# A change to a kernel

A Trainium2 kernel in raw Bass. Each change is traced through the code before it is run; then its result is given, and at the end why.

## The inputs

From the reference program:

~~~python
D_MODEL = 1024
BATCH = 1
SEQ = 128
DEPTH = 1
DEC_BATCH = 1
DEC_SEQ = 512
PAST_LEN = 128
GRID_W = 64
EPS = 1e-6
POOL_WIDTH = 256
POOL_GROUPS = 4
POOL_WINDOWS = (2, 4, 8, 16)
HYENA_WIDTH = 256
HYENA_BANDS = 16
HYENA_EMB = 1 + 2 * HYENA_BANDS
HYENA_FFN = 64
SCONV_WIDTH = 256
NA_HEADS = 8
NA_HEAD_DIM = 64
NA_WIDTH = NA_HEADS * NA_HEAD_DIM
NA_ROWS = 8
NA_COLS = 16
QBLK_COLS = 16
KBLK_COLS = 32
CTX_QBLK = 128
N_BRANCH = 4
IN_WIDTH = POOL_WIDTH + 3 * HYENA_WIDTH + 3 * SCONV_WIDTH + 3 * NA_WIDTH
MOE_GROUPS = 4
MOE_EXPERTS_PER_GROUP = 8
MOE_TOP_K = 2
MOE_D_FF = 256
kernel_name = 'hybrid_dit_step'
~~~

The reference program's inputs, by name, type and shape:

~~~text
x_prompt: float32 [1, 128, 1024]
x_sample: float32 [1, 512, 1024]
cache_k: float32 [1, 1, 128, 8, 64]
cache_v: float32 [1, 1, 128, 8, 64]
c: float32 [1, 1024]
c_ctx: float32 [1024]
w_ada: float32 [1, 1024, 6144]
b_ada: float32 [1, 6144]
norm_mix: float32 [1, 1024]
w_in: float32 [1, 1024, 3328]
w_gate: float32 [1, 1024, 4096]
b_gate: float32 [1, 4096]
pool_w: float32 [1, 4, 64, 64]
pool_scale: float32 [1, 256]
hyena_conv: float32 [1, 3, 768]
hyena_f1: float32 [1, 33, 64]
hyena_fb1: float32 [1, 64]
hyena_f2: float32 [1, 64, 64]
hyena_fb2: float32 [1, 64]
hyena_f3: float32 [1, 64, 256]
hyena_freq: float32 [1, 64]
hyena_decay: float32 [1, 256]
hyena_bias: float32 [1, 256]
sconv_w: float32 [1, 3, 256]
na_rpb: float32 [1, 8, 15, 31]
w_br_a: float32 [1, 256, 1024]
w_br_b: float32 [1, 256, 1024]
w_br_c: float32 [1, 256, 1024]
w_br_d: float32 [1, 512, 1024]
w_out: float32 [1, 1024, 1024]
norm_ffn: float32 [1, 1024]
w_route_group: float32 [1, 1024, 4]
b_route_group: float32 [1, 4]
w_route_exp: float32 [1, 4, 1024, 8]
b_route_exp: float32 [1, 4, 8]
w_e_gate: float32 [1, 4, 8, 1024, 256]
w_e_up: float32 [1, 4, 8, 1024, 256]
w_e_down: float32 [1, 4, 8, 256, 1024]
norm_final: float32 [1024]
~~~

## The kernel

This version passes the check below. Parts that the changes do not touch are left out, as marked.

~~~python
from contextlib import ExitStack
import numpy as np
import concourse.bass as bass
from concourse import mybir
F32 = mybir.dt.float32
U32 = mybir.dt.uint32
I32 = mybir.dt.int32
ALU = mybir.AluOpType
ACT = mybir.ActivationFunctionType
AX = mybir.AxisListType
P = 128
D = 1024
KD = D // P
TC, TL = 128, 512
T = TC + TL
NT = T // P
GRID_W = 64
HEADS, HD = 8, 64
NG, NE, FF = 4, 8, 256
EXPERTS = NG * NE
# ... lines 21 to 23 left out
PAD = 8
# ... lines 25 to 29 left out
RPB_PAD = 64
# ... lines 31 to 34 left out
TAB = 640
CHUNK = [[(64, 128, 1), (0, 64, 4)], [(0, 128, 1), (128, 128, 2)], [(0, 128, 2), (128, 128, 3)],
         [(0, 128, 3), (128, 64, 5)]]
CAP = 64
HD2 = D // 2
BLOCKS = -(-T // CAP)
LIST = BLOCKS * CAP
NPAIR = 2 * T
NOV = 20
FIXED, WIDE, PAIRED = 2, 8, 12
LONE = EXPERTS - PAIRED
HALFCAP = CAP // 2
# ... lines 47 to 71 left out
def pair(t):
    return [("p", t), ("pm", t), ("pn", t), ("p", t + 1)]
def layout(items):
    at, out = 0, {}
    for name, n in items:
        out[name] = (at, at + n)
        at += n
# ... lines 79 to 85 stand in the diff
             ("hyena_bias", 2), ("hyena_conv", 18), ("sconv_w", 6), ("fb1", 1), ("fb2", 1), ("freq", 1)])
def constants():
    f = np.float32
    blob = np.zeros((P, CB["_"][1]), f)
    def put(name, v):
        blob[:v.shape[0], CB[name][0]:CB[name][1]] = v
# ... lines 92 to 94 left out
    put("before", i[:, None] < i[None, :])
    dist = np.concatenate([np.abs(np.arange(TC) - TC // 2) / (TC / 2), np.abs(np.arange(TL) - TL // 2) / (TL / 2)])
    put("negdist", -dist.reshape(NT, P).T)
    put("gid", np.tile(np.arange(NG) - 64.0, (P, 1)))
# ... lines 99 to 104 stand in the diff
    for s, L in enumerate((TC, TL)):
        for side in range(2):
            t = np.arange(PAD) + side * (L - PAD)
            w = win[:, :, None]
            cnt = np.clip(t - w // 2 + w, 0, L) - np.clip(t - w // 2, 0, L)
# ... lines 110 to 116 left out
    put("place", np.tile(np.arange(2 * CAP), (P, 1)))
# ... lines 118 to 146 left out
    lists = np.full((EXPERTS, LIST), 2.0 * NPAIR, f)
# ... lines 148 to 154 left out
HALVES = {3 * i + h: (4 + i, h) for i in range(8) for h in range(2)}
def make_steps():
# ... lines 157 to 164 left out
    for b in range(len(BRANCHES)):
        for dj in range(KD):
# ... lines 167 to 176 left out
            if n == 0:
                s += [("ckT",)]
            s += [("br", b, dj)]
# ... lines 180 to 195 stand in the diff
assert len(AT) == len(STEPS)
def loads_of(step):
    k = step[0]
# ... lines 199 to 204 left out
    if k == "gate":
        n = step[1] * KD + step[2]
        early = [("ada",) + HALVES[n]] if n in HALVES else []
        return early + [("gate", step[1], step[2] // 2)]
    if k == "part":
# ... lines 210 to 216 stand in the diff
SLOTF = 2048
LAST = {}
for _s in STEPS:
# ... lines 220 to 235 left out
def build(nc, I, O):
    with ExitStack() as ctx:
        def sb(name, n, parts=P, dt=F32):
            return ctx.enter_context(nc.sbuf_tensor(name, [parts, n], dt))
        def sem(name):
            return ctx.enter_context(nc.semaphore(name))
        cb = sb("constants", CB["_"][1])
        colv = sb("colv", CV["_"][1])
# ... lines 244 to 250 stand in the diff
        a1 = small[:, 38:54].rearrange("p (k m) -> p k m", k=2)
        RA = sb("hT_region", KD * T)
        RR = sb("ring_region", (RING + HELD) * SLOTF)
        RY = sb("mixer_region", 6 * T)
        RQ = sb("qkv_region", 12 * T)
        RP = sb("padded_region", 8 * WPAD)
        RD = sb("dft_region", 8 * NBL + 2 * NBC + 6 * TL + 2 * TC)
        RB = sb("bias_region", 1792)
        RH = sb("hyena_region", 8800)
        def c_(name, parts=P):
            return cb[0:parts, CB[name][0]:CB[name][1]]
# ... lines 262 to 264 left out
        hT = RA[:, :].rearrange("p (k t) -> p k t", k=KD)
# ... lines 266 to 273 left out
        x1 = RQ[:, 4 * T:12 * T].rearrange("p (t d) -> p t d", t=NT)
# ... lines 275 to 291 left out
        merged = RD[:, 0:KD * T].rearrange("p (k t) -> p k t", k=KD)
# ... lines 293 to 301 left out
        bias = [RB[:, TAB * h:TAB * (h + 1)] if h < 2 else RH[:, TAB * (h - 2):TAB * (h - 1)] for h in range(HEADS)]
        hb = 6 * TAB
# ... lines 304 to 316 left out
        rowb = RH[:, 0:8 * D].rearrange("p (i d) -> p i d", i=8)
        h2row = RY[:, 0:2 * D].rearrange("p (i d) -> p i d", i=2)
        junk = RY[:, 2 * D:3 * D]
        pwb = ctx.enter_context(nc.sbuf_tensor("pool_w_blocks", [P, 2, P], F32))
        wA = small[:, 0:5]
# ... lines 322 to 327 stand in the diff
            nonlocal b0
# ... lines 329 to 339 stand in the diff
        fl5 = take(2 * BLOCKS)
        ovs = take(NOV * BLOCKS)
        ovr = take(2 * NOV + 1)
        ovi = sb("further_lists", 2 * NOV + 1)
        cnt = take(2)
        idx = [RB[:, EXPERTS * b:EXPERTS * (b + 1)] for b in range(2)]
        idxo = RB[:, 64:66]
# ... lines 347 to 352 stand in the diff
        keys = RB[0:EXPERTS, 768:800]
        kcol, rank, narrow, paired, opening = (RB[0:EXPERTS, 800 + i:801 + i] for i in range(5))
        expert_ids = RB[0:1, 832:864]
        cum = RB[:, 864:1056].rearrange("p (t e) -> p t e", e=EXPERTS)
        atplace = RP[:, 3 * D:3 * D + 2 * NT * 2 * CAP].rearrange("p (n j) -> p n j", j=2 * CAP)
# ... lines 358 to 397 left out
        psum_full = [sem(f"psum_full{i}") for i in range(4)]
        psum_free = [sem(f"psum_free{i}") for i in range(4)]
        ring_full = [sem(f"ring_full{i}") for i in range(RING + HELD)]
# ... lines 401 to 406 stand in the diff
        win_in, val_out, val_in = sem("window_in"), sem("values_out"), sem("values_in")
        h2_out = [sem(f"h2_out{i}") for i in range(2)]
        bias_in = [sem(f"bias_in{i}") for i in range(2)]
        x_again, kv_out, y_out = sem("x_again"), sem("kv_out"), sem("y_out")
        dve_own, act_own, pool_own = sem("dve_own"), sem("act_own"), sem("pool_own")
        (vec_done, scT_done, ssq_done, rms_done, xn_done, mod1_done, modulated, ident_in, rows_cleared, sin_in, sin_out, env_done, filt_done,
         abs_done, conv_done, u_done, hs_done, ysp_done, ya_pooled, yb_done, yc_done, padded_read, bias_ready01,
         bias_ready, exp_in, exp_out, merged_add, orow_done, mod_done, x1_done, ssq2_done, rms2_done,
         h2a_done, h2_done, gexp_in, gexp_out, mask_done, slots_done, flags_done, sel_done, list_ready) = (
            sem(n) for n in ("vec_done", "scT_done", "ssq_done", "rms_done", "xn_done", "mod1_done", "modulated", "ident_in", "rows_cleared", "sin_in",
# ... lines 417 to 421 left out
        def ps(step):
            return pair_ps[AT[step] % 4]
        def computed(eng, step):
            eng.wait_ge(psum_full[AT[step] % 4], AT[step] // 4 + 1)
        def drained(eng, step):
            eng.wait_ge(psum_free[AT[step] % 4], AT[step] // 4 + 1)
        def frees(ins, step):
            ins.then_inc(psum_free[AT[step] % 4], 1)
        def loaded(eng, name):
            slot, nth, _ = PLACE[name]
            eng.wait_ge(ring_full[slot], 16 * nth)
            return ring[slot]
        class Own:
            def __init__(self, eng, s):
                self.eng, self.s, self.n = eng, s, 0
            def put(self, ins):
                self.n += 1
                ins.then_inc(self.s, 1)
            def wait(self):
                self.eng.wait_ge(self.s, self.n)
            def link(self, ins):
                self.put(ins)
                self.wait()
# ... lines 445 to 484 left out
        def _(sp):
# ... lines 486 to 490 left out
            for name, _ in LOADS:
                at_slot, _, reader = PLACE[name]
# ... lines 493 to 511 left out
                if name == ("branch", 3, 1):
                    computed(sp, ("O", 4 * NT - 1))
                    sp.wait_ge(kv_out, 32)
                    sp.dma_start(x1[:, 0, :], I["x_prompt"][0]).then_inc(x_again, 16)
# ... lines 516 to 526 left out
            def load_down(e, s, done):
                for f in range(2):
                    src = wd[e][:, f, :] if isinstance(e, int) else wd[bass.ds(e, 1)].rearrange("a p k n -> (a p) k n")[:, f, :]
                    sp.dma_start(wsets[s][2][f], src).then_inc(done, 16)
# ... lines 531 to 537 stand in the diff
            sp.wait_ge(h2_done, NT)
            def expert_at(pos):
                return sp.value_load(expert_ids[0:1, pos:pos + 1].bitcast(I32), min_val=0, max_val=EXPERTS - 1)
            sp.wait_ge(ids_ready, 1)
# ... lines 542 to 544 left out
            before = None
            for pos in range(SETS, EXPERTS):
                e = expert_at(pos)
                sp.wait_ge(gu_full, END[pos - SETS] + 1)
                load_up(e, pos % SETS, w_full[pos % SETS])
                if pos > SETS:
                    sp.wait_ge(dn_full, END[pos - 1 - SETS] + 1)
                    load_down(before, (pos - 1) % SETS, wd_full[(pos - 1) % SETS])
                before = e
            sp.wait_ge(dn_full, END[EXPERTS - 1 - SETS] + 1)
            load_down(before, (EXPERTS - 1) % SETS, wd_full[(EXPERTS - 1) % SETS])
            n = n_further(sp)
            sp.wait_ge(dn_full, NBLK)
# ... lines 558 to 575 left out
        def _(pool):
            own = Own(pool, pool_own)
# ... lines 578 to 671 left out
            def router_weights():
                pool.dma_start(wroute[:, :, 0:NG], I["w_route_group"][0].rearrange("(k p) n -> p k n", p=P)
                               ).then_inc(route_in, 16)
                for g in range(NG):
                    pool.dma_start(wroute[:, :, NG + NE * g:NG + NE * (g + 1)],
                                   I["w_route_exp"][0, g].rearrange("(k p) n -> p k n", p=P)).then_inc(route_in, 16)
                pool.dma_start(rbias[:, 0:NG], I["b_route_group"][0].partition_broadcast(P)).then_inc(route_in, 16)
                pool.dma_start(rbias[:, NG:36], I["b_route_exp"][0].rearrange("g e -> (g e)").partition_broadcast(P)
                               ).then_inc(route_in, 16)
            for b in range(1, 4):
# ... lines 682 to 684 left out
                for dj in range(KD):
                    drained(pool, ("br", b, dj))
                    pool.tensor_tensor(merged[:, dj, :], merged[:, dj, :], gtmp, ALU.add).then_inc(merged_add, 1)
            for t in range(NT):
                k = 0 if t == 0 else 1
                pool.wait_ge(h2a_done, t + 1)
                if t == 0:
                    pool.wait_ge(rows_in, 128)
                pool.tensor_tensor(h2row[:, t % 2, :], h2row[:, t % 2, :], rowb[:, 6 + k, :], ALU.add
                                   ).then_inc(h2_done, 1)
                pool.wait_ge(h2_done, t + 1)
                for s in range(2):
# ... lines 697 to 704 stand in the diff
                pool.indirect_dma_start(xg[b], None, hid_rows, bass.IndirectOffsetOnAxis(ap=idx_ap, axis=0),
                                        bounds_check=2 * NPAIR - 1, oob_is_err=False).then_inc(xg_full[b], 16)
            def scatter(b, idx_ap):
                pool.indirect_dma_start(out_rows, bass.IndirectOffsetOnAxis(ap=idx_ap, axis=0), yg[b], None,
                                        bounds_check=2 * NPAIR - 1, oob_is_err=False).then_inc(y_sent[b], 16)
# ... lines 710 to 715 left out
            drained(pool, ("perm",))
# ... lines 717 to 761 left out
        def _(act):
            own = Own(act, act_own)
            act.dma_start(vrows[1][0:8, :], I["c_ctx"].rearrange("(r c) -> r c", c=P)).then_inc(cond_in, 16)
            act.dma_start(vrows[1][8:16, :], I["c"][0].rearrange("(r c) -> r c", c=P)).then_inc(cond_in, 16)
            def squares():
                act.wait_ge(x_in, 32)
                for t in range(NT):
                    own.put(act.activation(RA[:, D * t:D * (t + 1)], xrow[:, t, :], ACT.Square,
                                           accum_out=ssq[:, t:t + 1]))
# ... lines 771 to 786 left out
            for st in STEPS:
# ... lines 788 to 833 left out
                elif k == "pw":
                    computed(act, st)
                    j = st[1]
                    frees(act.activation(yT[:, j, :], ps(st)[:, W0:1024], ACT.Copy,
                                         scale=v_("pool_scale")[:, j:j + 1]), st)
# ... lines 839 to 848 left out
                elif k == "S":
# ... lines 850 to 853 left out
                    act.activation(s_sb[:, m % 2, 0:w], s_sb[:, m % 2, 0:w], ACT.Exp,
                                   bias=negmax[:, m % 2:m % 2 + 1], accum_out=expsum[:, m % 2:m % 2 + 1]
# ... lines 856 to 869 left out
                elif k == "gate":
                    b, dj = st[1:]
# ... lines 872 to 875 left out
                    if n >= 2:
                        drained(act, ("br", (n - 2) // KD, (n - 2) % KD))
# ... lines 878 to 895 stand in the diff
            def turned(n, u):
                act.wait_ge(xT_full, n + 1)
                if not isinstance(n, int) or n >= 2:
                    act.wait_ge(gu_full, n - 1)
                act.activation(xgT[u].rearrange("p k h b -> p (k h b)"), MX[u], ACT.Copy).then_inc(xT_free, 1)
# ... lines 901 to 927 left out
        def _(dve):
            own = Own(dve, dve_own)
            link, put = own.link, own.put
            ts, tt, stt = dve.tensor_scalar, dve.tensor_tensor, dve.scalar_tensor_tensor
# ... lines 932 to 986 left out
            def pool_mixer(j):
# ... lines 988 to 992 left out
                half = slice(64, P)
# ... lines 994 to 1020 left out
            def spread(t, h, a, b):
# ... lines 1022 to 1024 left out
                to, columns = pieces[-1]
                own.wait()
                return tt(to, columns(a), columns(b), ALU.add)
            def combine(st):
# ... lines 1029 to 1041 left out
                elif k == "pn":
                    drained(dve, ("pm", t))
                    put(spread(t, 1, right, y))
                    put(spread(t + 1, 1, left, y))
                    frees(tt(s, left, s, ALU.add), st)
                else:
# ... lines 1048 to 1053 stand in the diff
                re, im = ps(st)[0:m, 0:256], ps(st)[0:m, 512:768]
                hr, hi = hsp[0:m, 0, :], hsp[0:m, 1, :]
                t4 = [tsp[0:m, i, :] for i in range(4)]
# ... lines 1057 to 1161 left out
            for st in STEPS:
# ... lines 1163 to 1220 left out
                elif k == "p" and st[1] - 1 in PAIRS:
# ... lines 1222 to 1227 left out
                    elif t == 0:
# ... lines 1229 to 1233 left out
                        dve.memset(small[:, 54:55], 0.0).then_inc(padded_read, 1)
                elif k == "v" and st[1] == 0:
# ... lines 1236 to 1238 left out
                    tt(T4, B21, T2, ALU.subtract).then_inc(input_sums, 1)
# ... lines 1240 to 1244 left out
                elif k == "gate":
                    n = st[1] * KD + st[2]
                    if n in HALVES:
# ... lines 1248 to 1253 stand in the diff
                    drained(dve, ("part", 11, 1))
                    for kind in range(2):
                        put(dve.tensor_copy(mv[:, kind, :], col(5, kind)))
                        put(dve.tensor_copy(mv[:, 2 + kind, :], col(2, kind)))
                        put(stt(mv[:, 4 + kind, :], col(4, kind), 1.0, v_("norm_ffn"), ALU.add, ALU.mult))
                        put(dve.tensor_copy(mv[:, 6 + kind, :], col(3, kind)))
                    own.wait()
# ... lines 1261 to 1335 stand in the diff
                    frees(tt(fl5[0:32, 0:nb], ps(st)[0:32, 0:1].to_broadcast([32, nb]), c_("thr", 32), ALU.is_gt), st)
                    own.wait()
# ... lines 1338 to 1383 stand in the diff
                    frees(ins, st)
                elif k == "perm":
                    computed(dve, st)
                    put(ts(idx_pair.bitcast(U32), ps(st)[:, 2 * EXPERTS:2 * EXPERTS + PAIRED // 2], 2.0, c_("half"),
                           ALU.mult, ALU.add))
                    for b in range(2):
                        ins = ts(idx[b].bitcast(U32), ps(st)[:, EXPERTS * b:EXPERTS * (b + 1)], 2.0, c_("half"),
                                 ALU.mult, ALU.add)
                        if b == 0:
# ... lines 1393 to 1398 stand in the diff
                link(stt(cnt[0:32, 1:2], FC_PS[0:32, 0:1], -2.0, opening, ALU.add, ALU.add))
                put(dve.tensor_copy(ovr[0:1, 2 * NOV:2 * NOV + 1], FC_PS[0:1, 8:9]))
# ... lines 1401 to 1405 left out
            def list_further():
                dve.wait_ge(further_turned, 1)
                link(dve.tensor_copy(ovr[0:1, 0:2 * NOV], FL_PS[0:1, 16:16 + 2 * NOV]))
                dve.tensor_copy(ovi[0:1, :].bitcast(I32), ovr[0:1, :]).then_inc(list_ready, 1)
            def pair_slots():
                for s, sel in enumerate((selA, selB)):
                    sel3 = sel.rearrange("p t g e -> p t (g e)")
# ... lines 1413 to 1468 left out
        def _(pe):
            mm = pe.matmul
# ... lines 1471 to 1473 left out
            def turn(out, in_, n=P):
                return pe.transpose(out, in_, ident[0:n, 0:n])
# ... lines 1476 to 1506 left out
            for n, st in enumerate(STEPS):
# ... lines 1508 to 1647 left out
                elif k == "gate":
                    b, dj = st[1:]
# ... lines 1650 to 1653 left out
                elif k == "br":
                    b, dj = st[1:]
# ... lines 1656 to 1665 left out
                    for i in range(kb):
# ... lines 1667 to 1672 left out
                        else:
                            mm(p_[:, W0:W0 + TC], w[:, i % 2, at], src[:, 0:TC], start=(i == 0), stop=(i == kb - 1))
                            ins = mm(p_[:, W0 + TC:1024], w[:, i % 2, at],
                                     src[:, TC:T].rearrange("p (n r c) -> p r n c", n=4, r=GR), start=(i == 0),
                                     stop=(i == kb - 1))
# ... lines 1678 to 1722 stand in the diff
                        ins = mm(p_[:, EXPERTS * b:EXPERTS * (b + 1)],
                                 idxT[:, P * b:P * (b + 1)], perm,
# ... lines 1725 to 1732 left out
            def count_further():
                pe.wait_ge(flags_done, 1)
                mm(FC_PS[0:32, 0:1], c_("before")[0:32, 0:32], cnt[0:32, 0:1], start=True, stop=True)
                mm(FC_PS[0:1, 8:9], cnt[0:32, 0:1], c_("ones")[0:32, 0:1], start=True, stop=True).then_inc(flags_counted, 1)
            def list_further():
                nb = BLOCKS
                pe.wait_ge(sel_done, nb)
                ids = c_("blk", 32).rearrange("p (b i) -> p b i", i=2)
# ... lines 1741 to 1801 left out
            def up_of(n):
                at = BLOCK[n][0]
                if len(at) == 1:
                    pos = at[0]
# ... lines 1806 to 1810 left out
            def down_of(n):
                at = BLOCK[n][0]
                if len(at) == 1:
                    pos = at[0]
# ... lines 1815 to 1854 left out
    edge = _np.zeros(RPB_PAD, _np.float32)
# ... lines 1856 to 1864 left out
~~~

## The check

Each version is built for the chip and then run in the instruction-level simulator with its race detector on. The run must end, and the outputs must be finite and agree with the reference within bounds. A version can fail by a data race, a semaphore race, a deadlock, NaN or inf, wrong values, a read of memory that it has not written, or a refusal by the build. The simulator fills memory that was never written with NaN and refuses most reads of bytes that still belong to an earlier tile.

## Change 1, to the kernel above

~~~diff
--- before.py
+++ after.py
@@ -79,7 +79,7 @@
     out["_"] = (0, at)
     return out
 CB = layout([("ident", P), ("ones", P), ("before", P), ("negdist", NT), ("gid", NG),
-             ("eid", NE), ("slot0", EXPERTS), ("pair", 2 * NT), ("invwin", 2), ("edge", 2 * 4 * PAD),
+             ("eid", NE), ("slot0", EXPERTS), ("pair", 2 * NT), ("pairoff", 2 * NT), ("invwin", 2), ("edge", 2 * 4 * PAD),
              ("eps", 1), ("thr", BLOCKS), ("blk", 2 * BLOCKS), ("iota", NOV), ("half", 1), ("half_", 1), ("place", 2 * CAP), ("key", EXPERTS),
              ("keycol", 1), ("ranks", EXPERTS), ("fold", 2)])
 CV = layout([("b_ada", 48), ("norm_mix", 8), ("b_gate", 32), ("norm_ffn", 8), ("pool_scale", 2),
@@ -99,6 +99,7 @@
     put("eid", np.tile(np.arange(NE) - 64.0, (P, 1)))
     put("slot0", np.tile(np.arange(EXPERTS) * float(LIST), (P, 1)))
     put("pair", np.stack([s * T + t * P + i for s in range(2) for t in range(NT)], 1))
+    put("pairoff", np.stack([s * T + t * P + i for s in range(2) for t in range(NT)], 1) - 2.0 * NPAIR)
     win = np.array([[2, 8], [4, 16]])[i // 64]
     put("invwin", 1.0 / win)
     edge = np.ones((P, 2, 4, PAD))
@@ -180,16 +181,18 @@
             if att:
                 s += [("O", n)]
             n += 1
+            if (b, dj) == (3, 5):
+                s += [("shift",)]
         if b == 2:
             s += [("rows",)]
     for t in range(NT):
-        s += [("out", t)]
-        if t >= 1:
-            s += [("hT", t - 1)]
-        if t >= 2:
-            s += [("route", t - 2)]
-    s += [("hT", NT - 1), ("route", NT - 2), ("route", NT - 1)]
-    s += [("count",), ("pos",), ("ids",), ("blocks",), ("perm",)]
+        s += [("oa", t)]
+        if t:
+            s += [("hb", t - 1), ("route", t - 1)]
+        s += [("ha", t), ("ob", t)]
+        if t:
+            s += [("pos", t - 1)]
+    s += [("hb", NT - 1), ("route", NT - 1), ("early",), ("count",), ("pos", NT - 1), ("ids",), ("blocks",), ("perm",)]
     return s
 STEPS = make_steps()
 AT = {s: n for n, s in enumerate(STEPS)}
@@ -210,7 +213,7 @@
         return [("ada", step[1], step[2])]
     if k == "br":
         return [("branch", step[1], i) for i in range(BRANCHES[step[1]][2] // 2)]
-    if k == "out":
+    if k in ("oa", "ob"):
         return [("wout", i) for i in range(KD // 2)]
     return []
 RING, HELD = 4, 2
@@ -244,7 +247,7 @@
         ada = sb("ada", 48 * 2)
         mod = sb("mod", 8 * KD)
         scT = sb("scT", 16)
-        small = sb("small", 64)
+        small = sb("small", 72)
         ssq, rms, rstd = small[:, 10:15], small[:, 15:20], small[:, 20:25]
         negmax, expsum, rowmax, rsum = small[:, 25:27], small[:, 27:29], small[:, 29:31], small[:, 31:33]
         nrm = small[:, 33:37]
@@ -322,6 +325,10 @@
         wB = small[:, 5:10]
         wroute = RP[:, 0:KD * 36].rearrange("p (k n) -> p k n", k=KD)
         rbias = RP[:, 288:324]
+        wscaled = RY[:, 3072:3648].rearrange("p (i k n) -> p i k n", i=2, k=KD)
+        shifted = RY[:, 3648:3720].rearrange("p (i n) -> p i n", i=2)
+        products = RY[:, 0:576].rearrange("p (i n k) -> p i n k", i=2, k=KD)
+        shift_sums = RY[:, 576:648]
         lg = RP[:, 324:504].rearrange("p (t n) -> p t n", t=NT)
         b0 = 504
         def take(n):
@@ -329,11 +336,13 @@
             b0 += n
             return RP[:, b0 - n:b0]
         m32 = take(160).rearrange("p (t g e) -> p t g e", t=NT, g=NG)
-        selA = take(160).rearrange("p (t g e) -> p t g e", t=NT, g=NG)
-        selB = take(160).rearrange("p (t g e) -> p t g e", t=NT, g=NG)
+        sel = take(320).rearrange("p (s t g e) -> p s t g e", s=2, t=NT, g=NG)
+        selA, selB = sel[:, 0], sel[:, 1]
         posb = take(160).rearrange("p (t n) -> p t n", t=NT)
         gx = [take(20).rearrange("p (t g) -> p t g", t=NT) for _ in range(3)]
-        ex = [take(40).rearrange("p (t e) -> p t e", t=NT) for _ in range(5)]
+        ex = take(200).rearrange("p (i t e) -> p i t e", i=5, t=NT)
+        both_first = ex[:, 1:3]
+        ex = [ex[:, i] for i in range(5)]
         r5 = [take(5) for _ in range(12)]
         slotf = take(10)
         rankf = take(10)
@@ -347,6 +356,8 @@
         slotu = RB[:, 70:80]
         idsel = RB[:, 128:448].rearrange("p (n e) -> p n e", e=EXPERTS)
         ranked = RB[:, 448:608].rearrange("p (t e) -> p t e", e=EXPERTS)
+        early = RB[0:EXPERTS, 1640:1640 + 2 * CAP]
+        ssq_first, ssq_part = small[:, 55:60], small[:, 60:65]
         idxT = RB[0:EXPERTS, 1056:1568]
         idx_pair = RB[:, 608:608 + PAIRED // 2]
         perm = RB[0:EXPERTS, 736:768]
@@ -401,6 +412,7 @@
         blob_in, vecs_in, x_in, filt_in, dft_in, cache_in, bias01_in, pw_in, route_in, nfin_in = (
             sem(n) for n in ("blob_in", "vecs_in", "x_in", "filt_in", "dft_in", "cache_in", "bias01_in",
                              "pw_in", "route_in", "nfin_in"))
+        shift_ready, shift_done = sem("router_shift_products"), sem("router_shift_done")
         rows_out, rows_in, list_init, list_out, places_done, perm_done = (
             sem(n) for n in ("rows_out", "rows_in", "list_init", "list_out", "places_done", "perm_done"))
         rpb_out, cond_in, ada_summed = sem("rpb_out"), sem("cond_in"), sem("modulation_summed")
@@ -531,7 +543,7 @@
             def load_expert(e, s):
                 load_up(e, s, w_full[s])
                 load_down(e, s, wd_full[s])
-            computed(sp, ("out", NT - 1))
+            computed(sp, ("ob", NT - 1))
             for e in range(FIXED):
                 load_expert(e, RANKS.index(e))
             computed(sp, ("route", NT - 1))
@@ -697,8 +709,6 @@
                     pool.dma_start(hid_d[s * T + t * P:s * T + (t + 1) * P, :], h2row[:, t % 2, :]
                                    ).then_inc(h2_out[t % 2], 16)
             pool.dma_start(fin_n, I["norm_final"].partition_broadcast(P)).then_inc(nfin_in, 16)
-            for t in range(NT):
-                computed(pool, ("hT", t))
             hid_rows = hid_d.rearrange("n (h d) -> (n h) d", h=2)
             out_rows = out_d.rearrange("n (h d) -> (n h) d", h=2)
             def gather(b, idx_ap):
@@ -878,18 +888,26 @@
                     g = BRANCHES[b][1]
                     frees(act.activation(gate[:, n % 2, :], ps(st)[:, W0:1024], ACT.Sigmoid,
                                          bias=v_("b_gate")[:, KD * g + dj:KD * g + dj + 1]), st)
-                elif k == "out":
+                elif k == "oa":
                     t = st[1]
-                    act.wait_ge(x1_done, t + 1)
-                    own.link(act.activation(junk, x1[:, t, :], ACT.Square, accum_out=ssq[:, t:t + 1]))
-                    act.activation(rms[:, t:t + 1], ssq[:, t:t + 1], ACT.Sqrt, bias=c_("eps"), scale=1.0 / D
+                    if t == 0:
+                        act.wait_ge(rows_out, 16)
+                    act.wait_ge(x1_done, 2 * t + 1)
+                    own.link(act.activation(junk[:, 0:HD2], x1[:, t, 0:HD2], ACT.Square, accum_out=ssq_first[:, t:t + 1]))
+                    own.put(act.activation(ssq_part[:, t:t + 1], ssq_first[:, t:t + 1], ACT.Identity, bias=c_("eps"),
+                                           scale=1.0 / D))
+                elif k == "ob":
+                    t = st[1]
+                    act.wait_ge(x1_done, 2 * t + 2)
+                    own.link(act.activation(junk[:, HD2:D], x1[:, t, HD2:D], ACT.Square, accum_out=ssq[:, t:t + 1]))
+                    act.activation(rms[:, t:t + 1], ssq[:, t:t + 1], ACT.Sqrt, bias=ssq_part[:, t:t + 1], scale=1.0 / D
                                    ).then_inc(ssq2_done, 1)
-                elif k == "hT":
-                    t = st[1]
+                elif k in ("ha", "hb"):
+                    t, k0 = st[1], 4 * int(k == "hb")
                     computed(act, st)
-                    frees(act.activation(hT[:, :, P * t:P * (t + 1)],
-                                         ps(st)[:, :].rearrange("p (k t) -> p k t", k=KD), ACT.Copy), st)
-                elif k == "pos":
+                    frees(act.activation(hT[:, k0:k0 + 4, P * t:P * (t + 1)],
+                                         ps(st)[:, 0:HD2].rearrange("p (k t) -> p k t", k=4), ACT.Copy), st)
+                elif k == "perm":
                     act.wait_ge(gexp_in, 1)
                     act.activation(gx[1], gx[0], ACT.Exp)
                     act.activation(r5[4], r5[3], ACT.Exp).then_inc(gexp_out, 1)
@@ -1048,6 +1066,62 @@
                     drained(dve, ("pn", t - 1))
                     frees(spread(t, 0, left, s), st)
                 drained(dve, st)
+            def router_products():
+                mv = mod[:, :].rearrange("p (i m) -> p i m", m=KD)
+                dve.wait_ge(route_in, 16 * 7)
+                for kind in range(2):
+                    put(tt(wscaled[:, kind], wroute, mv[:, 4 + kind, :].unsqueeze(2).to_broadcast([P, KD, 36]), ALU.mult))
+                    put(tt(products[:, kind], wroute.rearrange("p k n -> p n k"),
+                           mv[:, 6 + kind, :].unsqueeze(1).to_broadcast([P, 36, KD]), ALU.mult))
+                own.wait()
+                dve.tensor_reduce(shift_sums, products.rearrange("p i n k -> p (i n) k"), AX.X, ALU.add).then_inc(shift_ready, 1)
+            def normal_rows(t):
+                dve.wait_ge(ssq2_done, t + 1)
+                link(dve.reciprocal(rstd[:, t:t + 1], rms[:, t:t + 1]))
+                stt(h2row[:, t % 2, :], x1[:, t, :], rstd[:, t:t + 1], rowb[:, 4 + min(t, 1), :], ALU.mult, ALU.mult
+                    ).then_inc(h2a_done, 1)
+            def route(t):
+                st = ("route", t)
+                one = slice(t, t + 1)
+                def first_max(vals, top, ids, scratch, out):
+                    link(dve.tensor_reduce(top, vals, AX.X, ALU.max))
+                    link(stt(scratch, vals, top, ids, ALU.is_equal, ALU.mult))
+                    link(dve.tensor_reduce(r5[11][:, one], scratch, AX.X, ALU.min))
+                    link(ts(out, ids, r5[11][:, one], None, ALU.is_equal))
+                computed(dve, st)
+                frees(stt(lg[:, t, :], ps(st)[:, 0:36], rstd[:, one], shifted[:, min(t, 1), :], ALU.mult, ALU.add), st)
+                drained(dve, st)
+                gl, el = lg[:, t, 0:NG], lg[:, t, NG:36].rearrange("p (g e) -> p g e", g=NG)
+                group = gx[2][:, t, :]
+                first_max(gl, r5[0][:, one], c_("gid"), gx[0][:, t, :], group)
+                link(tt(m32[:, t], el, group.unsqueeze(2).to_broadcast([P, NG, NE]), ALU.mult))
+                link(dve.tensor_reduce(ex[0][:, t, :], m32[:, t].rearrange("p g e -> p e g"), AX.X, ALU.add))
+                first_max(ex[0][:, t, :], r5[1][:, one], c_("eid"), ex[4][:, t, :], ex[1][:, t, :])
+                link(stt(ex[3][:, t, :], ex[1][:, t, :], -3e38, ex[0][:, t, :], ALU.mult, ALU.add))
+                first_max(ex[3][:, t, :], r5[2][:, one], c_("eid"), ex[4][:, t, :], ex[2][:, t, :])
+                link(tt(sel[:, :, t], both_first[:, :, t, :].unsqueeze(2).to_broadcast([P, 2, NG, NE]),
+                        group.unsqueeze(1).unsqueeze(3).to_broadcast([P, 2, NG, NE]), ALU.mult))
+                tt(m32[:, t], sel[:, 0, t], sel[:, 1, t], ALU.add).then_inc(mask_done, 1)
+                dve.wait_ge(mask_done, t + 1)
+                m = m32[:, t].rearrange("p g e -> p (g e)")
+                if t == 0:
+                    link(dve.tensor_copy(cum[:, 1], m))
+                elif t < NT - 1:
+                    link(tt(cum[:, t + 1], cum[:, t], m, ALU.add))
+            def lists(t):
+                st = ("pos", t)
+                computed(dve, st)
+                of_tile = sel[:, :, t].rearrange("p s g e -> p s (g e)")
+                frees(tt(ranked[:, 0:2, :], of_tile, ps(st)[:, 0:EXPERTS].unsqueeze(1).to_broadcast([P, 2, EXPERTS]),
+                         ALU.mult), st)
+                drained(dve, st)
+                link(dve.tensor_reduce(rankf.rearrange("p (s t) -> p s t", t=NT)[:, :, t], ranked[:, 0:2, :], AX.X, ALU.add))
+                for s in range(2):
+                    n = NT * s + t
+                    put(ts(atplace[:, n, :], c_("place"), rankf[:, n:n + 1], None, ALU.is_equal))
+                    put(ts(idsel[:, n, :], of_tile[:, s, :], c_("pairoff")[:, n:n + 1], None, ALU.mult))
+                own.wait()
+                dve.sem_inc(places_done, 1)
             def spectrum(kt):
                 st = ("dft", kt)
                 m = P if kt < 3 else NBC
@@ -1248,6 +1322,8 @@
                         sum_half(*HALVES[n])
                 elif k == "br":
                     merge(st[1], st[2])
+                    if st[1:] == (3, 3):
+                        router_products()
                 elif k == "rows":
                     mv = mod[:, :].rearrange("p (i m) -> p i m", m=KD)
                     drained(dve, ("part", 11, 0))
@@ -1261,75 +1337,45 @@
                     dve.sem_inc(mod_done, 1)
                     computed(dve, st)
                     frees(dve.tensor_copy(junk[0:64, 0:P], ps(st)[0:64, 0:P]), st)
-                elif k == "out":
-                    t = st[1]
-                    kind = 0 if t == 0 else 1
+                elif k == "shift":
                     computed(dve, st)
-                    if t == 0:
+                    for kind in range(2):
+                        ins = tt(shifted[:, kind, :], ps(st)[:, 36 * kind:36 * (kind + 1)], rbias, ALU.add)
+                        if kind == 0:
+                            put(ins)
+                    own.wait()
+                    frees(ins, st)
+                elif k in ("oa", "ob"):
+                    t, h = st[1], int(k == "ob")
+                    kind, half = min(t, 1), slice(HD2 * h, HD2 * (h + 1))
+                    computed(dve, st)
+                    if t == 0 and h == 0:
                         dve.wait_ge(rows_in, 128)
                         dve.wait_ge(x_again, 32)
-                        dve.wait_ge(rows_out, 16)
-                    tmp = h2row[:, t % 2, :]
-                    if t >= 2:
+                        computed(dve, ("shift",))
+                    tmp = h2row[:, t % 2, half]
+                    if t >= 2 and h == 0:
                         dve.wait_ge(h2_out[t % 2], 32 * (t // 2))
-                        computed(dve, ("hT", t - 2))
-                    frees(tt(tmp, ps(st)[:, :], rowb[:, 2 + kind, :], ALU.mult), st)
+                    frees(tt(tmp, ps(st)[:, 0:HD2], rowb[:, 2 + kind, half], ALU.mult), st)
                     drained(dve, st)
-                    tt(x1[:, t, :], x1[:, t, :], tmp, ALU.add).then_inc(x1_done, 1)
-                    dve.wait_ge(x1_done, t + 1)
-                    dve.wait_ge(ssq2_done, t + 1)
-                    link(dve.reciprocal(rstd[:, t:t + 1], rms[:, t:t + 1]))
-                    stt(tmp, x1[:, t, :], rstd[:, t:t + 1], rowb[:, 4 + kind, :], ALU.mult, ALU.mult
-                        ).then_inc(h2a_done, 1)
+                    tt(x1[:, t, half], x1[:, t, half], tmp, ALU.add).then_inc(x1_done, 1)
+                    dve.wait_ge(x1_done, 2 * t + h + 1)
+                    if (k, t) == ("ob", 0):
+                        normal_rows(0)
                 elif k == "route":
-                    t = st[1]
+                    route(st[1])
+                elif k == "pos":
+                    if st[1] == 0:
+                        put(dve.memset(idxT[:, 2 * P:4 * P], 0.0))
+                    lists(st[1])
+                    if st[1] < NT - 1:
+                        normal_rows(st[1] + 1)
+                elif k == "early":
                     computed(dve, st)
-                    dve.wait_ge(route_in, 16 * 7)
-                    frees(tt(lg[:, t, :], ps(st)[:, 0:36], rbias, ALU.add), st)
+                    frees(dve.tensor_copy(early, ps(st)[0:EXPERTS, 0:2 * CAP]), st)
+                    drained(dve, st)
                 elif k == "count":
-                    gl = lg[:, :, 0:NG]
-                    el = lg[:, :, NG:36].rearrange("p t (g e) -> p t g e", g=NG)
-                    drained(dve, ("route", NT - 1))
-                    def first_max(vals, top, n, ids, scratch, out):
-                        link(dve.tensor_reduce(top, vals, AX.X, ALU.max))
-                        link(tt(out, vals, top.unsqueeze(2).to_broadcast([P, NT, n]), ALU.is_equal))
-                        idb = ids.unsqueeze(1).to_broadcast([P, NT, n])
-                        link(tt(scratch, out, idb, ALU.mult))
-                        link(dve.tensor_reduce(r5[11], scratch, AX.X, ALU.min))
-                        link(tt(out, r5[11].unsqueeze(2).to_broadcast([P, NT, n]), idb, ALU.is_equal))
-                    first_max(gl, r5[0], NG, c_("gid"), gx[0], gx[2])
-                    link(tt(gx[0], gl, r5[0].unsqueeze(2).to_broadcast([P, NT, NG]), ALU.subtract))
-                    for t in range(NT):
-                        put(tt(m32[:, t], el[:, t], gx[2][:, t, :].unsqueeze(2).to_broadcast([P, NG, NE]), ALU.mult))
-                    own.wait()
-                    link(tt(ex[0], m32[:, :, 0, :], m32[:, :, 1, :], ALU.add))
-                    link(tt(ex[0], ex[0], m32[:, :, 2, :], ALU.add))
-                    link(tt(ex[0], ex[0], m32[:, :, 3, :], ALU.add))
-                    first_max(ex[0], r5[1], NE, c_("eid"), ex[4], ex[1])
-                    link(stt(ex[3], ex[1], -3e38, ex[0], ALU.mult, ALU.add))
-                    first_max(ex[3], r5[2], NE, c_("eid"), ex[4], ex[2])
-                    tt(r5[3], r5[2], r5[1], ALU.subtract).then_inc(gexp_in, 1)
-                    for t in range(NT):
-                        g = gx[2][:, t, :].unsqueeze(2).to_broadcast([P, NG, NE])
-                        put(tt(selA[:, t], ex[1][:, t, :].unsqueeze(1).to_broadcast([P, NG, NE]), g, ALU.mult))
-                        put(tt(selB[:, t], ex[2][:, t, :].unsqueeze(1).to_broadcast([P, NG, NE]), g, ALU.mult))
-                    own.wait()
-                    flat = "p t g e -> p (t g e)"
-                    m = m32.rearrange("p t g e -> p t (g e)")
-                    link(tt(m32.rearrange(flat), selA.rearrange(flat), selB.rearrange(flat), ALU.add))
-                    put(dve.tensor_copy(cum[:, 1], m[:, 0]))
-                    link(tt(cum[:, 2], m[:, 0], m[:, 1], ALU.add))
-                    link(tt(cum[:, 3], cum[:, 2], m[:, 2], ALU.add))
-                    link(tt(cum[:, 4], cum[:, 3], m[:, 3], ALU.add))
-                    tt(cum[:, 5], cum[:, 4], m[:, 4], ALU.add).then_inc(mask_done, 1)
-                    dve.wait_ge(gexp_out, 1)
-                    link(dve.tensor_reduce(r5[5], gx[1], AX.X, ALU.add))
-                    link(ts(r5[6], r5[4], 1.0, None, ALU.add))
-                    link(tt(r5[7], r5[5], r5[6], ALU.mult))
-                    link(dve.reciprocal(wA, r5[7]))
-                    put(tt(wB, wA, r5[4], ALU.mult))
                     computed(dve, st)
-                    put(dve.memset(idxT[:, 2 * P:4 * P], 0.0))
                     nb = BLOCKS
                     put(stt(kcol, ps(st)[0:32, 0:1], float(EXPERTS), c_("keycol", 32), ALU.mult, ALU.add))
                     put(stt(keys, ps(st)[0:32, 32:64], float(EXPERTS), c_("key", 32), ALU.mult, ALU.add))
@@ -1338,46 +1384,22 @@
                     link(ts(keys, keys, kcol, None, ALU.is_gt))
                     link(dve.tensor_reduce(rank, keys, AX.X, ALU.add))
                     ts(perm, c_("ranks", 32), rank, None, ALU.is_equal).then_inc(perm_done, 1)
-                    put(ts(narrow, rank, WIDE - 0.5, None, ALU.is_gt))
-                    put(ts(paired, rank, LONE - 0.5, None, ALU.is_gt))
-                    for s, sel in enumerate((selA, selB)):
-                        ids = c_("pair")[:, NT * s:NT * (s + 1)].unsqueeze(2).to_broadcast([P, NT, EXPERTS])
-                        to = idsel[:, NT * s:NT * (s + 1), :]
-                        sel3 = sel.rearrange("p t g e -> p t (g e)")
-                        link(ts(to, ids, -2.0 * NPAIR, None, ALU.add))
-                        put(tt(to, to, sel3, ALU.mult))
-                elif k == "pos":
-                    computed(dve, ("ids",))
-                    frees(dve.tensor_copy(expert_ids.bitcast(I32), ps(("ids",))[0:1, 0:EXPERTS]), ("ids",))
-                    drained(dve, ("ids",))
+                elif k == "ids":
+                    computed(dve, st)
+                    frees(dve.tensor_copy(expert_ids.bitcast(I32), ps(st)[0:1, 0:EXPERTS]), st)
+                    drained(dve, st)
                     dve.sem_inc(ids_ready, 1)
-                    computed(dve, st)
-                    frees(dve.tensor_copy(posb, ps(st)[:, 0:160].rearrange("p (t n) -> p t n", t=NT)), st)
-                    drained(dve, st)
-                    for s, sel in enumerate((selA, selB)):
-                        sel3 = sel.rearrange("p t g e -> p t (g e)")
-                        link(tt(ranked, sel3, posb, ALU.mult))
-                        link(dve.tensor_reduce(rankf[:, NT * s:NT * (s + 1)], ranked, AX.X, ALU.add))
-                    for n in range(2 * NT):
-                        put(ts(atplace[:, n, :], c_("place"), rankf[:, n:n + 1], None, ALU.is_equal))
-                    own.wait()
-                    dve.sem_inc(places_done, 1)
-                    drained(dve, ("count",))
-                    put(tt(fl5[0:32, 0:1], fl5[0:32, 0:1], paired, ALU.mult))
-                    put(tt(fl5[0:32, 1:2], fl5[0:32, 1:2], narrow, ALU.mult))
-                    link(tt(opening, narrow, paired, ALU.add))
-                    dve.tensor_reduce(cnt[0:32, 0:1], fl5[0:32, 0:BLOCKS], AX.X, ALU.add).then_inc(flags_done, 1)
                 elif k == "blocks":
                     computed(dve, st)
                     for b in range(2):
-                        ins = dve.tensor_copy(idxT[:, P * b:P * (b + 1)].rearrange("e (h j) -> e h j", h=2),
-                                              ps(st)[0:EXPERTS, CAP * b:CAP * (b + 1)].unsqueeze(1)
-                                              .to_broadcast([EXPERTS, 2, CAP]))
-                        put(ins)
+                        at = slice(CAP * b, CAP * (b + 1))
+                        put(tt(idxT[:, P * b:P * (b + 1)].rearrange("e (h j) -> e h j", h=2),
+                               *(x.unsqueeze(1).to_broadcast([EXPERTS, 2, CAP]) for x in
+                                 (ps(st)[0:EXPERTS, at], early[:, at])), ALU.add))
                     for b in range(2):
-                        ins = dve.tensor_copy(idxT[:, P * (2 + b):P * (3 + b)].rearrange("e (h b j) -> e h b j", h=2, b=2)
-                                              [:, :, b, :], ps(st)[0:EXPERTS, 0:HALFCAP].unsqueeze(1)
-                                              .to_broadcast([EXPERTS, 2, HALFCAP]))
+                        ins = tt(idxT[:, P * (2 + b):P * (3 + b)].rearrange("e (h b j) -> e h b j", h=2, b=2)[:, :, b, :],
+                                 *(x.unsqueeze(1).to_broadcast([EXPERTS, 2, HALFCAP]) for x in
+                                   (ps(st)[0:EXPERTS, 0:HALFCAP], early[:, 0:HALFCAP])), ALU.add)
                         if b == 0:
                             put(ins)
                     own.wait()
@@ -1393,6 +1415,21 @@
                             put(ins)
                     own.wait()
                     frees(ins, st)
+            gl = lg[:, :, 0:NG]
+            link(tt(gx[0], gl, r5[0].unsqueeze(2).to_broadcast([P, NT, NG]), ALU.subtract))
+            tt(r5[3], r5[2], r5[1], ALU.subtract).then_inc(gexp_in, 1)
+            put(ts(narrow, rank, WIDE - 0.5, None, ALU.is_gt))
+            link(ts(paired, rank, LONE - 0.5, None, ALU.is_gt))
+            put(tt(fl5[0:32, 0:1], fl5[0:32, 0:1], paired, ALU.mult))
+            put(tt(fl5[0:32, 1:2], fl5[0:32, 1:2], narrow, ALU.mult))
+            link(tt(opening, narrow, paired, ALU.add))
+            dve.tensor_reduce(cnt[0:32, 0:1], fl5[0:32, 0:BLOCKS], AX.X, ALU.add).then_inc(flags_done, 1)
+            dve.wait_ge(gexp_out, 1)
+            link(dve.tensor_reduce(r5[5], gx[1], AX.X, ALU.add))
+            link(ts(r5[6], r5[4], 1.0, None, ALU.add))
+            link(tt(r5[7], r5[5], r5[6], ALU.mult))
+            link(dve.reciprocal(wA, r5[7]))
+            link(tt(wB, wA, r5[4], ALU.mult))
             def count_further():
                 dve.wait_ge(flags_counted, 1)
                 nb = BLOCKS
@@ -1678,45 +1715,61 @@
                 elif k == "rows":
                     pe.wait_ge(mod_done, 1)
                     ins = turn(p_[0:64, 0:P], mod[:, 0:64])
-                elif k == "out":
-                    t = st[1]
+                elif k == "shift":
+                    pe.wait_ge(shift_ready, 1)
+                    ins = mm(p_[:, 0:72], c_("ones"), shift_sums, start=True, stop=True)
+                elif k in ("oa", "ob"):
+                    t, half = st[1], int(k == "ob")
                     if t == 0:
                         pe.wait_ge(merged_add, 3 * KD)
                     for kt in range(KD):
                         if kt % 2 == 0:
                             w = loaded(pe, ("wout", kt // 2)).rearrange("p (k n) -> p k n", k=2)
-                        for half in range(2):
-                            ins = mm(p_[:, 512 * half:512 * (half + 1)], merged[:, kt, P * t:P * (t + 1)],
-                                     w[:, kt % 2, 512 * half:512 * (half + 1)], start=(kt == 0), stop=(kt == KD - 1))
-                elif k == "hT":
-                    t = st[1]
-                    pe.wait_ge(h2_done, t + 1)
-                    for kt in range(KD):
-                        ins = turn(p_[:, P * kt:P * (kt + 1)], h2row[:, t % 2, P * kt:P * (kt + 1)])
+                        ins = mm(p_[:, 0:HD2], merged[:, kt, P * t:P * (t + 1)],
+                                 w[:, kt % 2, HD2 * half:HD2 * (half + 1)], start=(kt == 0), stop=(kt == KD - 1))
+                elif k in ("ha", "hb"):
+                    t, half = st[1], int(k == "hb")
+                    pe.wait_ge(x1_done, 2 * t + half + 1)
+                    for i in range(4):
+                        kt = 4 * half + i
+                        ins = turn(p_[:, P * i:P * (i + 1)], x1[:, t, P * kt:P * (kt + 1)])
                 elif k == "route":
                     t = st[1]
-                    drained(pe, ("hT", t))
-                    pe.wait_ge(route_in, 16 * 7)
+                    drained(pe, ("shift",))
                     for kt in range(KD):
-                        ins = mm(p_[:, 0:36], hT[:, kt, P * t:P * (t + 1)], wroute[:, kt, :], start=(kt == 0),
+                        if kt % 4 == 0:
+                            drained(pe, ("hb" if kt else "ha", t))
+                        ins = mm(p_[:, 0:36], hT[:, kt, P * t:P * (t + 1)], wscaled[:, min(t, 1), kt, :], start=(kt == 0),
                                  stop=(kt == KD - 1))
                 elif k == "count":
-                    pe.wait_ge(mask_done, 1)
-                    mm(p_[0:EXPERTS, 0:1], cum[:, 5], c_("ones")[:, 0:1], start=True, stop=True)
-                    ins = mm(p_[0:EXPERTS, 32:64], c_("ones")[:, 0:EXPERTS], cum[:, 5], start=True, stop=True)
+                    pe.wait_ge(mask_done, NT)
+                    total = (cum[:, NT - 1], m32[:, NT - 1].rearrange("p g e -> p (g e)"))
+                    for i in range(2):
+                        mm(p_[0:EXPERTS, 0:1], total[i], c_("ones")[:, 0:1], start=(i == 0), stop=(i == 1))
+                    for i in range(2):
+                        ins = mm(p_[0:EXPERTS, 32:64], c_("ones")[:, 0:EXPERTS], total[i], start=(i == 0), stop=(i == 1))
                 elif k == "pos":
-                    mm(p_[:, 0:160], c_("before"), m32.rearrange("p t g e -> p (t g e)"), start=True, stop=False)
-                    ins = mm(p_[:, 32:160], c_("ones"), cum[:, 1:NT].rearrange("p t e -> p (t e)"), start=False,
-                             stop=True)
+                    t = st[1]
+                    pe.wait_ge(mask_done, t + 1)
+                    ins = mm(p_[:, 0:EXPERTS], c_("before"), m32[:, t].rearrange("p g e -> p (g e)"), start=True,
+                             stop=(t == 0))
+                    if t:
+                        ins = mm(p_[:, 0:EXPERTS], c_("ones"), cum[:, t], start=False, stop=True)
+                elif k == "early":
+                    pe.wait_ge(places_done, NT - 1)
+                    for i, at in enumerate(NT * s + t for s in range(2) for t in range(NT - 1)):
+                        ins = mm(p_[0:EXPERTS, 0:2 * CAP], idsel[:, at, :], atplace[:, at, :], start=(i == 0),
+                                 stop=(i == 2 * NT - 3))
                 elif k == "ids":
                     pe.wait_ge(perm_done, 1)
                     ins = mm(p_[0:1, 0:EXPERTS], c_("blk", 32).rearrange("p (b i) -> p b i", i=2)[:, 0, 0:1], perm,
                              start=True, stop=True)
                 elif k == "blocks":
-                    pe.wait_ge(places_done, 1)
-                    for i in range(2 * NT):
-                        ins = mm(p_[0:EXPERTS, 0:2 * CAP], idsel[:, i, :], atplace[:, i, :], start=(i == 0),
-                                 stop=(i == 2 * NT - 1))
+                    pe.wait_ge(places_done, NT)
+                    drained(pe, ("early",))
+                    for s in range(2):
+                        ins = mm(p_[0:EXPERTS, 0:2 * CAP], idsel[:, NT * s + NT - 1, :], atplace[:, NT * s + NT - 1, :],
+                                 start=(s == 0), stop=(s == 1))
                 elif k == "perm":
                     drained(pe, ("blocks",))
                     for b in range(2):
~~~

### Trace

1. Hunks in order.
 - `CB` gains `pairoff`, filled as `pair - 2.0 * NPAIR`.
 - Steps: `out`/`hT` become `oa`, `ob`, `ha`, `hb`. `shift` follows (3,5), `pos` is per tile, and `early` is new.
 - `loads_of` accepts `oa`/`ob`. `small` grows to 72 columns.
 - RY views: `wscaled` 3072:3648, `shifted` 3648:3720, `products` 0:576, `shift_sums` 576:648.
 - `sel` joins selA and selB; `ex` becomes one take. RB gains `early` at 1640:1768. Two semaphores are added.
 - SP waits on `ob`; Pool loses its `hT` waits; ACT squares by halves and evaluates the exps at `perm`.
 - DVE gains `router_products`, `normal_rows`, `route`, `lists` and a tail after the loop. PE follows.

2. Spaces. `ssq_first` is 55:60 and `ssq_part` 60:65; the memset column 54 stays clear. RY has 6*640 = 3840 columns and `shifted` ends at 3720. `early` ends at 1768 of 1792, above idxT's end at 1568. `sel` takes 320 and `ex` 200, the old totals, so later takes keep their offsets.

3. Does `products` overwrite mixer data still being read? It is written after `merge(3, 3)`, when branches 0 to 2 are past on PE. Branch 3 has at least four k-tiles, since the load `("branch", 3, 1)` exists. RY's 6T columns equal three two-tile mixers. The attention source's definition is left out, so its region is inferred. `rows` already writes `junk` inside RY after branch 2.

4. Router data. `route_in` reaches 16*7 from 1+4+2 DMAs. The `router_weights()` call is in left-out lines, which sit before the `dj` loop or after the tile loops; nothing printed makes it depend on branch 3's end. `wscaled` and `products` are put, then `own.wait()`, then the reduce raises `shift_ready`. PE multiplies ones by [128,72], summing over partitions into every row. `shifted` kind 0 is waited; kind 1 raises psum_free, PE's route waits `drained(pe, ("shift",))`, and DVE's route waits on that matmul. RAW is closed. h2row overwrites `shift_sums` only after `computed(dve, ("shift",))`.

5. Order by hand. t=0: oa0, ha0, ob0. t=1: oa1, hb0, route0, ha1, ob1, pos0. t=4: oa4, hb3, route3, ha4, ob4, pos3; then hb4, route4, early, count, pos4, ids, blocks, perm. `x1_done` goes 1, 2, … 10; ha t waits 2t+1 and hb t 2t+2. DVE raises 2 before `normal_rows(0)` waits `ssq2_done` 1, which ACT raises after ha0 and ob0. No cycle. For t=4, normal_rows(4) runs in pos3 after ob4, before route4 reads rstd.

6. h2row reuse. oa2 waits h2_out[0] ≥ 32, tile 0's two DMAs; oa4 waits 64. Tile 1's normal rows come at pos0, before oa2, and oa3 waits h2_out[1] ≥ 32. h2a_done reaches 5: once at ob0 and four times at pos0..3. PE no longer reads h2row, so the lost `hT` wait protects nothing there. Pool's gathers still follow `drained(pool, ("perm",))`.

7. ACT. `ssq_part` is put; ob's `own.link` waits for the whole act_own count, so the Sqrt's bias is ready. It evaluates sqrt(second/D + first/D + eps), the full mean square. Junk's first write waits `rows_out` 16.

8. Route arithmetic. hT now holds raw x1; logits are rstd·(x1·wscaled) + shifted, with kind min(t,1), equal to normalising first. first_max: ids are negative, non-matches give 0, and min picks the lowest id. Could the `sel` product be refused? Its free shape is [2,4,8], three free dimensions. The Trainium skill's VectorE operand-state page names tensor_tensor's layout as three 3-D patterns, and its SBUF page takes partitions separately from the element steps. It fits, with both inputs in SBUF from partition 0.

9. Prefix. t=0 sets cum1=m0, t=1 cum2, t=3 cum4; pos t adds ones·cum[t], linked on DVE before mask_done t+1. Count uses cum4 + m4 after mask_done 5. Its two groups share a bank: the first closes before the second's start clears bits, which the skill's PSUM page allows; column 0 keeps its data.

10. Lists. rankf[:, :, t] has stride NT, index NT*s+t, matching atplace and idsel. places_done counts 1..5 after own.wait; early waits 4 with 8 matmuls (last i = 7 = 2*NT-3), and blocks waits 5 and `drained early` with tile 4's two. DVE adds both, one PSUM and one SBUF input, so idxT equals the old sum of ten.

11. The old copy into `posb` is gone. Does a later reader remain? The printed uses only built rankf, now built directly. `pair_slots`' body is left out; it keeps rankf available. No printed reader remains.

12. The removed `drained(dve, ("count",))` guarded fl5. Count, pos4, ids, blocks, perm are consecutive, so perm takes count's PSUM slot. PE needs count's psum_free before that overwrite (wait in left-out lines), and DVE's `computed` on perm then orders the tail. `narrow` and `paired` are closed by the link; both fl5 puts by the link on `opening`.

13. Exps. ACT's perm branch waits gexp_in, raised by DVE right after its loop; DVE then waits gexp_out. DVE's perm needs PE alone, so neither waits on the other in a ring. ids: the copy is drained before ids_ready.

14. Weighing. No printed line produces a failure. The riskiest new access is the tail's read of fl5, closed by perm reusing count's slot; next are early RY reuse, closed by `computed` in merge(3,3), and the hidden users of posb and RY's upper columns. The forecast is a pass, with doubt for left-out lines.

Verdict before the run: it passes the check (chance of passing: 77 in 100).

### Result

The version passed the check. It also gave the right result on a Trainium2 chip.

## Why change 1 passed

A near version deadlocked:

~~~text
DeadlockException: Deadlock detected!
simulate(): machine quiescent with 17 timeline(s) still parked — deadlock:
  Core 0: DVE waits for PE, PE waits for DVE.
  The program has branches, so an instruction said to be still to come may never run.
  Core 0: DVE is stuck at I-4539 (TensorCopy, kernel.py:1375): psum_full2 (Sem102) is 77 and must be >= 78. PE I-7573 (Matmu
~~~

From that version to this one:

~~~diff
--- before.py
+++ after.py
@@ -1758,6 +1758,6 @@
                 elif k == "early":
                     pe.wait_ge(places_done, NT - 1)
-                    for i, n in enumerate(NT * s + t for s in range(2) for t in range(NT - 1)):
-                        ins = mm(p_[0:EXPERTS, 0:2 * CAP], idsel[:, n, :], atplace[:, n, :], start=(i == 0),
+                    for i, at in enumerate(NT * s + t for s in range(2) for t in range(NT - 1)):
+                        ins = mm(p_[0:EXPERTS, 0:2 * CAP], idsel[:, at, :], atplace[:, at, :], start=(i == 0),
                                  stop=(i == 2 * NT - 3))
                 elif k == "ids":
~~~

The weakest place is PE's `early` branch. It sits inside `for n, st in enumerate(STEPS)`, where `n` is the step index. Its inner loop names its variable `at`, in `for i, at in enumerate(NT * s + t for s in range(2) for t in range(NT - 1))`. The `t` and `s` of the generator stay local to it, so `n` survives the branch.

The near version wrote `for i, n in enumerate(...)`. Its last value is 5*1+3 = 8, so after the eighth matmul `n` was 8. The increment that ends a PE step is in left-out lines. The loop variable's name is all that differs between the two versions, so something after that loop reads `n`; the missing increment in the message points to the choice of semaphore, which `computed` makes by `AT[step] % 4`. With 8 % 4 = 0 the increment would go to `psum_full0`.

The message fits: DVE waits at a TensorCopy for `psum_full2` to reach 78, and it is 77. By `AT[step] // 4 + 1` that is step 77*4+2 = 310. Line 1375, counted from the hunk that starts at new line 1337, is `frees(dve.tensor_copy(early, ...), st)`, so the step is `early`. DVE cannot go on to `perm_done`, which PE's `ids` needs, so each waits for the other; the message names the two engines, but its PE end is cut off.

The deciding rule is Python's, visible in the code: an inner `for` rebinds the outer loop's name until its next trip. The passing run and the chip run agree.

The trace in hindsight. The forecast was right. Steps 5, 9, 10 and 12 carried it: wait counts, prefix sums, early matmuls and slot reuse. Step 10 counted eight matmuls in `early` but did not ask whether the loop's name collides with the step index `n`, the place where the near version broke.

Step 3 inferred the attention source's region. Step 14 credits a `computed` in `merge(3, 3)`, whose body is left out, as are the body of `pair_slots` in step 11, the PE slot wait in step 12 and the placing of `router_weights()` in step 4. The pass settles these for the checked run: no race, deadlock or wrong value appeared, and the chip's result was right.

To carry over. When a new loop is added inside a branch of an unrolled step loop, check that its variable does not rebind the name that the end of the step uses to choose its semaphore.
